# A change to a kernel

A Trainium2 kernel in raw Bass. Each change is traced through the code before it is run; then its result is given, and at the end why.

## The inputs

From the reference program:

~~~python
D_MODEL = 1024
BATCH = 1
SEQ = 128
DEPTH = 2
DEC_BATCH = 1
DEC_SEQ = 512
PAST_LEN = 256
GRID_W = 64
HEAD_DIM = 64
RET_HEADS = 4
RWKV_HEADS = 8
MLSTM_HEADS = 4
RET_W = RET_HEADS * HEAD_DIM
RWKV_W = RWKV_HEADS * HEAD_DIM
MLSTM_W = MLSTM_HEADS * HEAD_DIM
MIX_W = RET_W + RWKV_W + MLSTM_W
RWKV_DECAY_RANK = 64
RWKV_A_RANK = 64
RWKV_GATE_RANK = 128
MLSTM_GATES = 2 * 2 * MLSTM_HEADS
RET_IN = 4 * RET_W
RWKV_IN = 3 * RWKV_W + RWKV_DECAY_RANK + RWKV_A_RANK + RWKV_GATE_RANK
MLSTM_IN = 4 * MLSTM_W + MLSTM_GATES
IN_COLS = RET_IN + RWKV_IN + MLSTM_IN
CHUNK = 128
ROPE_BASE = 10000.0
PEER_HEADS = 8
PEER_NKEYS = 128
PEER_EXPERTS = PEER_NKEYS * PEER_NKEYS
PEER_QDIM = 256
PEER_HALF = PEER_QDIM // 2
PEER_TOPK = 16
PEER_BLOCK = 128
DEEPNORM_ALPHA = (2 * DEPTH) ** 0.25
DEEPNORM_BETA = (8 * DEPTH) ** -0.25
LN_EPS = 1e-5
kernel_name = 'hybrid_ret_rwkv7_mlstm_peer_dit_step'
~~~

The reference program's inputs, by name, type and shape:

~~~text
x_prompt: float32 [1, 128, 1024]
x_sample: float32 [1, 512, 1024]
c: float32 [1, 1024]
state_ret: float32 [1, 2, 2, 4, 64, 64]
state_rwkv: float32 [1, 2, 2, 8, 64, 64]
state_mlstm_c: float32 [1, 2, 2, 4, 64, 64]
state_mlstm_n: float32 [1, 2, 2, 4, 64]
state_mlstm_m: float32 [1, 2, 2, 4]
c_ctx: float32 [1024]
w_mod: float32 [2, 1024, 6144]
b_mod: float32 [2, 6144]
w_in: float32 [2, 1024, 3856]
w_out: float32 [2, 1024, 1024]
ret_decay: float32 [2, 2, 4]
ret_gn: float32 [2, 2, 256]
rwkv_mu: float32 [2, 1792]
rwkv_w0: float32 [2, 2, 512]
rwkv_w_up: float32 [2, 2, 64, 512]
rwkv_a0: float32 [2, 2, 512]
rwkv_a_up: float32 [2, 2, 64, 512]
rwkv_g_up: float32 [2, 128, 512]
rwkv_kk: float32 [2, 512]
rwkv_ka: float32 [2, 512]
rwkv_rk: float32 [2, 512]
rwkv_gn: float32 [2, 2, 512]
mlstm_conv: float32 [2, 3, 512]
mlstm_gate_bias: float32 [2, 2, 2, 4]
mlstm_gn: float32 [2, 2, 256]
ln1: float32 [2, 2, 1024]
ln2: float32 [2, 2, 1024]
peer_wq: float32 [2, 1024, 2048]
peer_keys: float32 [2, 8, 2, 128, 128]
peer_u: float32 [2, 16384, 1024]
peer_v: float32 [2, 16384, 1024]
~~~

## The kernel

This version passes the check below. Parts that the changes do not touch are left out, as marked.

~~~python
from contextlib import ExitStack
import concourse.bass as bass
from concourse import mybir
P = 128
D_MODEL = 1024
KC = D_MODEL // P
NT = 5
TOK = NT * P
LAT = TOK - P
DEPTH = 2
HD = 64
CT_RW = 14
CT = CT_RW + 4
COLS = 1 + P + 1 + LAT + 1
IN = COLS - 2
TM = 1552
ML_V, ML_O, GATES = 1024, 1280, 1536
TOPK = 16
NB = 64
NBATCH = TOK // NB
GRP = 4
NGRP = P // GRP
NPRM = 46
EPS = 1e-5
# ... lines 25 to 30 stand in the diff
ds = bass.ds
def tile(nc, ctx, name, shape, dt=F32):
    return ctx.enter_context(nc.sbuf_tensor(f"{name}_{nc.next_id()}", shape, dt))
class Chain:
    def __init__(self, eng, sem):
        self.eng, self.sem, self.n = eng, sem, 0
    def inc(self, ins):
        self.n += 1
        ins.then_inc(self.sem, 1)
    def sync(self):
        self.eng.wait_ge(self.sem, self.n)
    def __call__(self, ins):
        self.inc(ins)
        self.sync()
class Phase:
    def __init__(self, nc, sems):
        self.nc, self.names, self.ctx = nc, sems.split(), ExitStack()
    def __enter__(self):
        self.s = {n: self.ctx.enter_context(self.nc.semaphore(f"{n}_{self.nc.next_id()}")) for n in self.names}
        return self
    def __exit__(self, *a):
        self.ctx.close()
    def sem(self, n):
        return self.s[n]
    def sb(self, name, shape, dt=F32):
        return tile(self.nc, self.ctx, name, shape, dt)
    def meet(self):
        nums = [h.num for h in self.s.values()]
        self.nc.gpsimd.sem_clear(range(min(nums), max(nums) + 1))
        self.nc.all_engine_barrier()
# ... lines 61 to 65 left out
def of_layer(ap, layer):
    names = " ".join("abcdefg"[:len(ap.shape) - 1])
    rest = names.split()
    return ap[ds(layer, 1)].rearrange(f"l {names} -> (l {rest[0]}) {' '.join(rest[1:])}")
def tile_cols(t):
    return 1 if isinstance(t, int) else t * P + 2
def load_all(nc, loads):
    with Phase(nc, "loaded") as ph:
        with nc.Block() as block:
            @block.sync
            def _(sp):
                for dst, src in loads:
                    sp.dma_start(dst, src).then_inc(ph.sem("loaded"), 16)
                sp.wait_ge(ph.sem("loaded"), 16 * len(loads))
        ph.meet()
def build(nc, D):
    with ExitStack() as ctx:
        def sb(name, shape, dt=F32):
            return tile(nc, ctx, name, shape, dt)
        PS = ctx.enter_context(nc.psum_tensor("PS", [P, 8, 512], F32))
        ident = sb("ident", [P, P])
        ones = sb("ones", [P, P])
        modT = sb("modT", [P, NT, 32])
        grow = sb("grow", [2, 2, D_MODEL])
        selc = sb("selc", [2, 2, P])
        X = D["x_work"]
        load_all(nc, [(ident[:], D["c_ident"]), (ones[:], D["c_ones"]), (selc[:], D["c_selc"]), (X, D["x"])])
        with nc.Fori(0, DEPTH) as layer:
            modulation(nc, D, layer, modT, grow, PS, ident)
            with ExitStack() as mixer:
                def mb(name, shape, dt=F32):
                    return tile(nc, mixer, name, shape, dt)
                B = {"chan": mb("chan", [P, CT, COLS]),
                     "tokm": mb("tokm", [P, NT, TM]),
                     "prm": mb("prm", [P, NPRM])}
                with nc.sbuf_tensor("hT", [P, KC, TOK], F32) as hT:
                    normalise(nc, X, hT, modT, 0, PS, ident)
                    project_in(nc, D, layer, hT, B, PS)
                B["kkn"] = mb("kkn", [P, 4, IN])
                B["gates"] = mb("gates", [P, NT, 16])
                prepare(nc, D, layer, B, PS)
                B["Y"] = mb("Y", [P, NT, D_MODEL])
# ... lines 108 to 119 stand in the diff
    with Phase(nc, "cond_loaded bias_loaded w0_loaded w1_loaded w2_loaded silu_ready w_used rows_ready cols_ready mod_ready") as ph:
        S = ph.sem
        cond = ph.sb("cond", [P, KC, 2])
        scond = ph.sb("scond", [P, KC, 2])
        bmod = ph.sb("bmod", [2, 6 * D_MODEL])
        mrow = ph.sb("mrow", [2, 6 * D_MODEL])
        wm = ph.sb("wm", [P, NW, HALF])
        with nc.Block() as block:
            @block.sync
            def _(sp):
                sp.dma_start(cond[:], D["cond"]).then_inc(S("cond_loaded"), 16)
                sp.dma_start(bmod[:], of_layer(D["b_mod"], layer)).then_inc(S("bias_loaded"), 16)
                for i in range(16):
                    hf, kc = divmod(i, 8)
                    if i >= NW:
                        sp.wait_ge(S("w_used"), i - NW + 1)
                    sp.dma_start(wm[:, i % NW, :], of_layer(D["w_mod"], layer)[kc * P:(kc + 1) * P, hf * HALF:(hf + 1) * HALF]).then_inc(S(f"w{i % NW}_loaded"), 16)
            @block.scalar
            def _(act):
                act.wait_ge(S("cond_loaded"), 16)
                act.activation(scond[:], cond[:], ACT.Silu).then_inc(S("silu_ready"), 1)
            @block.tensor
            def _(pe):
                pe.wait_ge(S("silu_ready"), 1)
                for i in range(16):
                    hf, kc = divmod(i, 8)
                    pe.wait_ge(S(f"w{i % NW}_loaded"), 16 * (i // NW + 1))
# ... lines 147 to 153 left out
                for k, sec in enumerate((0, 1, 3, 4)):
                    for c in range(KC):
                        j = k * KC + c
                        mm = pe.transpose(PS[:, 6, 2 * j:2 * j + 2],
                                          mrow[:, (sec * KC + c) * P:(sec * KC + c + 1) * P], ident[0:2, 0:2])
                mm.then_inc(S("cols_ready"), 1)
            @block.vector
            def _(dve):
                dve.wait_ge(S("bias_loaded"), 16)
                for hf in range(2):
                    dve.wait_ge(S("w_used"), 8 * hf + 8)
                    dve.tensor_tensor(mrow[:, hf * HALF:(hf + 1) * HALF], PS[0:2, 0:6, :].rearrange("p b n -> p (b n)"),
                                      bmod[:, hf * HALF:(hf + 1) * HALF], ALU.add).then_inc(S("rows_ready"), 1)
                dve.wait_ge(S("rows_ready"), 2)
                dve.tensor_copy(grow[:, 0, :], mrow[:, 2 * D_MODEL:3 * D_MODEL]).then_inc(S("mod_ready"), 1)
                dve.tensor_copy(grow[:, 1, :], mrow[:, 5 * D_MODEL:6 * D_MODEL]).then_inc(S("mod_ready"), 1)
                dve.wait_ge(S("cols_ready"), 1)
                cols = PS[:, 6, 0:64].rearrange("p (j c) -> p c j", c=2)
                dve.tensor_copy(modT[:, 0, :], cols[:, 0, :]).then_inc(S("mod_ready"), 1)
                dve.tensor_copy(modT[:, 1:NT, :], bc(cols[:, 1, :], 1, NT - 1)).then_inc(S("mod_ready"), 1)
                dve.wait_ge(S("mod_ready"), 4)
                for c in (8, 24):
                    dve.tensor_scalar(modT[:, :, c:c + 8], modT[:, :, c:c + 8], 1.0, None, ALU.add).then_inc(S("mod_ready"), 1)
                dve.wait_ge(S("mod_ready"), 6)
        ph.meet()
def normalise(nc, X, hT, modT, first, PS, ident):
    with Phase(nc, "x_loaded var_ready root_ready norm_ready turned dve_step done") as ph:
        S = ph.sem
        x = ph.sb("nx", [P, D_MODEL])
        xn = ph.sb("nxn", [P, D_MODEL])
        st = ph.sb("nst", [P, 2, 6])
        mv = ph.sb("nmv", [P, 4])
        with nc.Fori(0, NT) as t:
            with nc.Block() as block:
                @block.sync
                def _(sp):
                    sp.dma_start(x[:], of_layer(X, t)).then_inc(S("x_loaded"), 16)
                @block.vector
                def _(dve):
# ... lines 193 to 198 left out
                    dve.tensor_scalar(mv[:, 2:3], mv[:, 1:2], EPS, None, ALU.add).then_inc(S("var_ready"), 1)
                    dve.wait_ge(S("root_ready"), 1)
                    ch(dve.reciprocal(mv[:, 3:4], mv[:, 2:3]))
                    dve.tensor_scalar(xn[:], x[:], mv[:, 0:1], mv[:, 3:4], ALU.subtract, ALU.mult).then_inc(S("norm_ready"), 1)
                @block.scalar
                def _(act):
                    act.wait_ge(S("var_ready"), 1)
                    act.activation(mv[:, 2:3], mv[:, 2:3], ACT.Sqrt).then_inc(S("root_ready"), 1)
                    act.wait_ge(S("turned"), 1)
                    m = modT[:, ds(t, 1), :].rearrange("p a j -> p (a j)")
                    for k in range(KC):
                        act.activation(hT[:, k, ds(t * P, P)], PS[:, k // 4, (k % 4) * P:(k % 4 + 1) * P], ACT.Identity,
                                       scale=m[:, first + 8 + k:first + 9 + k], bias=m[:, first + k:first + k + 1]).then_inc(S("done"), 1)
                    act.wait_ge(S("done"), KC)
                @block.tensor
                def _(pe):
                    pe.wait_ge(S("norm_ready"), 1)
                    for k in range(KC):
                        mm = pe.transpose(PS[:, k // 4, (k % 4) * P:(k % 4 + 1) * P], xn[:, k * P:(k + 1) * P], ident[:])
                    mm.then_inc(S("turned"), 1)
            ph.meet()
def project_in(nc, D, layer, hT, B, PS):
    chan, tokm, prm = B["chan"], B["tokm"], B["prm"]
    with Phase(nc, "prm_loaded pads_zero wa_loaded wb_loaded acc_ready acc_read ta_loaded tb_loaded tacc_ready tacc_read") as ph:
        S = ph.sem
        wt = ph.sb("wt", [P, 2, KC, P])
# ... lines 225 to 228 left out
        with nc.Block() as block:
            @block.sync
            def _(sp):
                sp.dma_start(prm[:], of_layer(D["prm"], layer)).then_inc(S("prm_loaded"), 16)
                sp.wait_ge(S("prm_loaded"), 16)
                with sp.Fori(0, CT // 2) as i:
                    for b in range(2):
                        sp.wait_ge(S("acc_ready"), i * 2 + b + 1)
                        sp.dma_start(wt[:, b], of_layer(of_layer(D["w_ch"], layer), i * 2 + b)).then_inc(S(WL[b]), 16)
                w_tm = of_layer(D["w_tm"], layer)
                for i, w in enumerate(widths):
                    if i >= 2:
                        sp.wait_ge(S("tacc_ready"), NT * (i - 1))
                    sp.dma_start(wk[:, i % 2, :, 0:w], w_tm[:, :, i * 512:i * 512 + w]).then_inc(S(TL[i % 2]), 16)
            @block.gpsimd
            def _(pool):
                for c in (0, 1 + P, COLS - 1):
                    pool.memset(chan[:, :, c:c + 1], 0.0).then_inc(S("pads_zero"), 1)
                pool.wait_ge(S("pads_zero"), 3)
            @block.tensor
            def _(pe):
                pe.sem_inc(S("acc_ready"), 2)
# ... lines 251 to 270 left out
            def _(act):
                act.sem_inc(S("acc_read"), 4)
                with act.Fori(0, CT // 2) as i:
                    for b in range(2):
                        act.wait_ge(S("acc_ready"), i * 2 + b + 3)
                        act.activation(chan[:, ds(i * 2 + b, 1), P + 2:P + 2 + LAT].rearrange("p a n -> p (a n)"),
                                       PS[:, 2 * b, :], ACT.Copy).then_inc(S("acc_read"), 1)
                        act.activation(chan[:, ds(i * 2 + b, 1), 1:P + 1].rearrange("p a n -> p (a n)"),
                                       PS[:, 2 * b + 1, 0:P], ACT.Copy).then_inc(S("acc_read"), 1)
                act.wait_ge(S("acc_read"), 4 + 2 * CT)
            @block.vector
            def _(dve):
                n = 0
                for i, w in enumerate(widths):
                    for t in range(NT):
                        dve.wait_ge(S("tacc_ready"), n + 1)
                        dve.tensor_copy(tokm[:, t, i * 512:i * 512 + w], PS[:, 4 + n % 4, 0:w]).then_inc(S("tacc_read"), 1)
                        n += 1
                dve.wait_ge(S("tacc_read"), n)
        ph.meet()
def prepare(nc, D, layer, B, PS):
    chan, tokm, prm, kkn, gates = B["chan"], B["tokm"], B["prm"], B["kkn"], B["gates"]
    with Phase(nc, "c_loaded shifted conv_ready silu_done low_done key_ready square_ready sums_ready root_ready z_ready ln_ready dve_step act_step") as ph:
        S = ph.sem
# ... lines 295 to 307 left out
        with nc.Block() as block:
            @block.sync
            def _(sp):
                for dst, src in loads:
                    sp.dma_start(dst, src).then_inc(S("c_loaded"), 16)
            @block.vector
            def _(dve):
# ... lines 315 to 318 left out
                dve.tensor_tensor(rw[:, :, 1:IN + 1], rw[:, :, 1:IN + 1], tmp[:], ALU.add).then_inc(S("shifted"), 1)
# ... lines 320 to 326 left out
                dve.tensor_tensor(t0, t0, t1, ALU.add).then_inc(S("conv_ready"), 1)
                dve.wait_ge(S("c_loaded"), 16 * len(loads))
                dve.tensor_tensor(gates[:], tokm[:, :, GATES:TM], bc(gbias[:], 1, NT), ALU.add).then_inc(S("z_ready"), 1)
# ... lines 330 to 376 left out
            def _(pe):
                pe.wait_ge(S("square_ready"), 1)
                pe.wait_ge(S("c_loaded"), 16 * len(loads))
                for i in range(8):
                    a = (0, 321)[i % 2]
                    n = (321, IN - 321)[i % 2]
                    pe.matmul(PS[:, i, 0:n], blk[:], t2[:, i // 2, a:a + n], start=True, stop=True).then_inc(S("sums_ready"), 1)
        ph.meet()
def rwkv(nc, D, layer, B, PS, ident, ones):
    with ExitStack() as ctx:
        def sb(name, shape, dt=F32):
            return tile(nc, ctx, name, shape, dt)
# ... lines 389 to 402 left out
        with Phase(nc, "zeroed") as ph:
            with nc.Block() as block:
                @block.gpsimd
                def _(pool):
                    pool.memset(W["state"][:], 0.0).then_inc(ph.sem("zeroed"), 1)
                    pool.memset(B["Y"][:], 0.0).then_inc(ph.sem("zeroed"), 1)
                    pool.wait_ge(ph.sem("zeroed"), 2)
# ... lines 410 to 415 left out
def rwkv_tiles(nc, B, W, PS, ident, ones, tiles):
# ... lines 417 to 427 left out
    with Phase(nc, "cur_ready z_ready a_ready vt_turned sg_ready rate_ready vt_ready cum_ready exp_ready feat_ready "
                   "tok_turned tok_ready g_ready g_read l_ready inv_start pow_ready pow_dve pow_act merge_ready merge_act merge_dve "
                   "lm_ready rh_ready rhn_ready sa_ready sas_ready y_ready chunk_done dve_step") as ph:
        S = ph.sem
        with nc.Block() as block:
            @block.scalar
            def _(act):
                for d in range(2):
# ... lines 436 to 438 left out
                    act.activation(low[:], chan[:, 12, ds(c0, P)], ACT.Copy).then_inc(S("cur_ready"), 1)
                    act.activation(v[:], chan[:, 8:12, ds(c0, P)], ACT.Copy).then_inc(S("cur_ready"), 1)
# ... lines 441 to 447 left out
                    act.activation(vt[:], PS[:, 2, :], ACT.Copy).then_inc(S("vt_ready"), 1)
# ... lines 449 to 455 left out
                    act.activation(btk[:], PS[:, 6, :], ACT.Copy).then_inc(S("tok_ready"), 1)
                    act.activation(ktk[:], PS[:, 7, :], ACT.Copy).then_inc(S("tok_ready"), 1)
                    for k in range(3):
                        act.wait_ge(S("pow_ready"), 4 * d + k + 1)
                        act.activation(E[:], bank2(0), ACT.Copy).then_inc(S("pow_act"), 1)
                        act.activation(ET[:], bank2(2), ACT.Copy).then_inc(S("pow_act"), 1)
                    for k in range(3):
                        act.wait_ge(S("merge_ready"), 6 * d + 2 * k + 1)
                        act.activation(E[:], bank2(0), ACT.Copy).then_inc(S("merge_act"), 1)
                    act.wait_ge(S("rh_ready"), d + 1)
                    act.activation(by_parity(RH[:], HD), halves(0), ACT.Copy, scale=-1.0).then_inc(S("rhn_ready"), 1)
                    act.wait_ge(S("sa_ready"), d + 1)
                    act.activation(SA[:], PS[:, 2, :], ACT.Copy).then_inc(S("sas_ready"), 1)
            @block.vector
            def _(dve):
                ch = Chain(dve, S("dve_step"))
                for d in range(2):
# ... lines 473 to 483 left out
                    last = P - 1 if d == 0 else 0
# ... lines 485 to 631 left out
        def sb(name, shape, dt=F32):
            return tile(nc, ctx, name, shape, dt)
# ... lines 634 to 648 left out
                def _(pool):
                    pool.memset(W["state"][:], 0.0).then_inc(S("zeroed"), 1)
                    pool.memset(W["m"][:], 0.0).then_inc(S("zeroed"), 1)
                    pool.memset(W["va"][:], 1.0).then_inc(S("zeroed"), 1)
                    pool.wait_ge(S("zeroed"), 3)
                @block.scalar
                def _(act):
                    act.activation(W["rdec"][:], W["rdec"][:], ACT.Exp).then_inc(S("lg_ready"), 1)
                    act.wait_ge(S("dist_ready"), 1)
                    act.activation(W["wret"][:], W["wret"][:], ACT.Exp).then_inc(S("w_ready"), 1)
                    act.activation(W["fret"][:], W["fret"][:], ACT.Exp).then_inc(S("w_ready"), 1)
                    act.wait_ge(S("w_ready"), 2)
# ... lines 661 to 678 left out
def linear_tiles(nc, B, W, PS, ident, ones, tiles):
# ... lines 680 to 688 left out
    with Phase(nc, "cur_ready v_ready qk_turned qk_ready b_ready diag_ready cb_ready logs_ready w_ready s_ready sc_ready "
                   "sct_turned sct_ready o_ready u_ready chunk_done dve_step") as ph:
        S = ph.sem
        with nc.Block() as block:
            @block.gpsimd
            def _(pool):
                for d in range(2):
                    if d:
                        pool.wait_ge(S("chunk_done"), d)
                    for i, c0 in enumerate((512, ML_V)):
                        pool.tensor_copy(va[:, 4 * i:4 * i + 4, 0:HD], tokm[:, ds(tiles[d], 1), c0:c0 + 256].rearrange("p a (h n) -> p (a h) n", h=4)).then_inc(S("v_ready"), 1)
            @block.scalar
            def _(act):
                for d in range(2):
# ... lines 703 to 707 left out
                    act.activation(qT[:, 2:4, :], chan[:, 14:16, ds(c0, P)], ACT.Copy).then_inc(S("cur_ready"), 1)
                    act.activation(kT[:, 2:4, :], chan[:, 16:18, ds(c0, P)], ACT.Copy).then_inc(S("cur_ready"), 1)
                    act.wait_ge(S("qk_turned"), d + 1)
                    act.activation(qT[:, 0:2, :], heads(4, P)[:, 0:2, :], ACT.Copy).then_inc(S("qk_ready"), 1)
                    act.activation(kT[:, 0:2, :], heads(4, P)[:, 2:4, :], ACT.Copy).then_inc(S("qk_ready"), 1)
                    act.wait_ge(S("logs_ready"), d + 1)
                    act.activation(Dm[:], Dm[:], ACT.Exp).then_inc(S("w_ready"), 1)
                    act.activation(sm[:], sm[:], ACT.Exp).then_inc(S("w_ready"), 1)
                    act.wait_ge(S("sct_turned"), d + 1)
                    act.activation(SCT[:], PS[:, 4:6, :].rearrange("p b (h n) -> p (b h) n", n=P), ACT.Copy).then_inc(S("sct_ready"), 1)
            @block.vector
            def _(dve):
                ch = Chain(dve, S("dve_step"))
                for d in range(2):
# ... lines 722 to 724 left out
                    dve.tensor_tensor(diag[:], bc(ident[:], 1, 4), bc(c[:], 2, P), ALU.mult).then_inc(S("diag_ready"), 1)
# ... lines 726 to 738 left out
                    dve.wait_ge(S("w_ready"), 2 * d + 2)
# ... lines 740 to 751 left out
                    dve.wait_ge(S("o_ready"), d + 1)
# ... lines 753 to 773 left out
            def _(pe):
                for d in range(2):
# ... lines 776 to 802 left out
                    mm.then_inc(S("o_ready"), 1)
# ... lines 804 to 810 left out
def post_norm_dve(dve, S, ch, t, x, st, mv, lnr):
# ... lines 812 to 815 left out
    dve.tensor_scalar(mv[:, 2:3], mv[:, 1:2], EPS, None, ALU.add).then_inc(S("var_ready"), 1)
# ... lines 817 to 820 left out
    dve.tensor_tensor(t[:], t[:], lnr[:, 1, :], ALU.add).then_inc(S("row_ready"), 1)
def mix_out(nc, D, layer, B, X, grow, selc, PS, ident):
    with ExitStack() as ctx:
        def sb(name, shape, dt=F32):
            return tile(nc, ctx, name, shape, dt)
# ... lines 826 to 835 left out
def mix_tile(nc, B, W, X, grow, selc, PS, ident, t, cond):
# ... lines 837 to 839 left out
    with Phase(nc, "x_loaded stored cur_ready rk_ready heads_ready gate_ready gb_ready gbs_ready hvar_ready hroot_ready mix_ready "
                   "turned T_ready out_ready var_ready root_ready row_ready dve_step") as ph:
        S = ph.sem
        with nc.Block() as block:
            @block.sync
            def _(sp):
                sp.dma_start(x[:], of_layer(X, t)).then_inc(S("x_loaded"), 16)
                sp.wait_ge(S("row_ready"), 1)
                sp.dma_start(of_layer(X, t), y[:]).then_inc(S("stored"), 16)
                sp.wait_ge(S("stored"), 16)
            @block.scalar
            def _(act):
                act.activation(W["glow"][:], chan[:, 13, ds(c0, P)], ACT.Copy).then_inc(S("cur_ready"), 1)
                act.activation(v[:], chan[:, 8:12, ds(c0, P)], ACT.Copy).then_inc(S("cur_ready"), 1)
# ... lines 854 to 857 left out
                act.activation(gb[:], PS[:, 4:6, :].rearrange("p b n -> p (b n)"), ACT.Copy).then_inc(S("gbs_ready"), 1)
# ... lines 859 to 861 left out
                act.activation(T[:], PS[:, 6:8, :].rearrange("p b (k n) -> p (b k) n", n=P), ACT.Copy).then_inc(S("T_ready"), 1)
# ... lines 863 to 887 left out
            def _(dve):
# ... lines 889 to 898 left out
                dve.tensor_scalar(W["var"][:], W["var"][:], 1.0 / HD, EPS, ALU.mult, ALU.add).then_inc(S("hvar_ready"), 1)
# ... lines 900 to 919 left out
def route(nc, D, layer, h2T, PS, ident):
    with ExitStack() as ctx:
        def sb(name, shape, dt=F32):
            return tile(nc, ctx, name, shape, dt)
# ... lines 924 to 942 left out
def queries(nc, D, layer, h2T, scores, iota, PS):
    with Phase(nc, "k_loaded wa_loaded wb_loaded acc_ready q_ready s_ready s_read") as ph:
        S = ph.sem
        wt = ph.sb("wt", [P, 2, KC, P])
# ... lines 947 to 949 left out
        with nc.Block() as block:
            @block.sync
            def _(sp):
                sp.dma_start(keys[:], of_layer(D["keys"], layer)).then_inc(S("k_loaded"), 16)
                sp.dma_start(iota[:], D["c_iota"]).then_inc(S("k_loaded"), 16)
                with sp.Fori(0, 8) as i:
                    for b in range(2):
                        sp.wait_ge(S("acc_ready"), i * 2 + b + 1)
                        sp.dma_start(wt[:, b], of_layer(of_layer(D["wq"], layer), i * 2 + b)).then_inc(S(WL[b]), 16)
            @block.tensor
            def _(pe):
                pe.sem_inc(S("acc_ready"), 2)
# ... lines 962 to 977 left out
            def _(act):
                act.sem_inc(S("q_ready"), 4)
                with act.Fori(0, 8) as i:
                    for b in range(2):
                        act.wait_ge(S("acc_ready"), i * 2 + b + 3)
                        act.wait_ge(S("s_ready"), i * 2 + b + 1)
                        act.activation(qT[:, b, P:TOK], PS[:, 2 * b, :], ACT.Copy).then_inc(S("q_ready"), 1)
                        act.activation(qT[:, b, 0:P], PS[:, 2 * b + 1, 0:P], ACT.Copy).then_inc(S("q_ready"), 1)
            @block.vector
            def _(dve):
                dve.sem_inc(S("s_read"), 4)
                dve.sem_inc(S("s_ready"), 2)
# ... lines 990 to 997 left out
def top_tile(nc, ph, K, scores, slots, iota, PS, ident, t):
    S = ph.sem
    NEG = -3.0e38
    with nc.Block() as block:
        @block.scalar
        def _(act):
            act.activation(K["s"][:], scores[:, ds(t, 1), :, :].rearrange("p a g n -> p (a g) n"), ACT.Copy).then_inc(S("cur_ready"), 1)
            act.wait_ge(S("e_ready"), 1)
            act.activation(K["tv"][:], K["tv"][:], ACT.Exp).then_inc(S("exp_ready"), 1)
            act.wait_ge(S("turned"), 1)
            act.activation(slots[:, :, ds(t * P, P)], PS[:, 0, 0:3 * P].rearrange("p (a n) -> p a n", a=3), ACT.Copy).then_inc(S("done"), 1)
            act.wait_ge(S("done"), 1)
        @block.vector
        def _(dve):
            ch = Chain(dve, S("dve_step"))
            def top16(src, work, val, idx, n):
# ... lines 1014 to 1018 left out
                for g in range(n):
                    ch.inc(dve.match_replace(work[:, g, :], val[:, g, 0:8], src[:, g, :], NEG))
# ... lines 1021 to 1031 left out
            ch(dve.tensor_tensor(K["cand"][:].rearrange("p h (i j) -> p h i j", i=TOPK),
                                 bc(v2[:, :, 0, :], 3, TOPK), bc(v2[:, :, 1, :], 2, TOPK), ALU.add))
            top16(K["cand"], K["cand2"], K["tv"], K["ti"], 8)
            ch.inc(dve.tensor_copy(K["sum"][:], K["tv"][:, :, 0]))
            ch.inc(dve.tensor_scalar(K["hi"][:], K["ti"][:], 4, None, ALU.logical_shift_right))
            ch(dve.tensor_scalar(K["lo"][:], K["ti"][:], 15, None, ALU.bitwise_and))
            dve.tensor_tensor(K["tv"][:], K["tv"][:], bc(K["sum"][:], 2, TOPK), ALU.subtract).then_inc(S("e_ready"), 1)
            ch.inc(dve.tensor_copy(K["hl"][:, 0], K["hi"][:]))
            ch(dve.tensor_copy(K["hl"][:, 1], K["lo"][:]))
            i2 = K["if"][:].rearrange("p (h x) k -> p h x k", x=2)
            one4 = K["one"][:].rearrange("p (h k) r -> p h k r", h=8)
            for x in range(2):
                ch(dve.tensor_tensor(K["one"][:], bc(K["hl"][:, x].rearrange("p h k -> p (h k)"), 2, TOPK), bc(iota[:, 0:TOPK], 1, P), ALU.is_equal))
                ch(dve.tensor_tensor(one4, one4, bc(i2[:, :, x, :], 2, TOPK), ALU.mult))
                ch(dve.tensor_reduce(K["sl"][:, x, :], K["one"][:], AX, ALU.add))
            dve.wait_ge(S("exp_ready"), 1)
            ch(dve.tensor_reduce(K["sum"][:], K["tv"][:], AX, ALU.add))
# ... lines 1049 to 1051 left out
        def _(pe):
            pe.wait_ge(S("slots_ready"), 1)
            for i in range(3):
                mm = pe.transpose(PS[:, 0, i * P:(i + 1) * P], K["sl"][:, i, :], ident[:])
            mm.then_inc(S("turned"), 1)
    ph.meet()
def spread(nc, D, ph, cur, A, Bh, Wt, slots, iota, PS, n):
    S = ph.sem
    with nc.Block() as block:
        @block.scalar
        def _(act):
            act.activation(cur[:], slots[:, :, ds(n * NB, NB)], ACT.Copy).then_inc(S("cur_ready"), 1)
            for q in range(NB // 4):
                act.wait_ge(S("w_ready"), q + 1)
                act.activation(Wt[:, :, 4 * q:4 * q + 4], PS[:, q % 8, :].rearrange("p (t e) -> p e t", t=4), ACT.Copy).then_inc(S("w_read"), 1)
        @block.vector
        def _(dve):
            dve.wait_ge(S("cur_ready"), 1)
            for t in range(NB):
                if t % 8 == 0:
                    dve.tensor_tensor(Bh[:, t:t + 8, :], bc(cur[:, 1, t:t + 8], 2, P), bc(iota[:], 1, 8), ALU.is_equal).then_inc(S("b_ready"), 1)
                if t >= 16 and t % 4 == 0:
                    dve.wait_ge(S("w_ready"), t // 4 - 3)
                dve.tensor_scalar(A[:, t % 16, :], iota[:], cur[:, 0, t:t + 1], cur[:, 2, t:t + 1], ALU.is_equal, ALU.mult).then_inc(S("a_ready"), 1)
        @block.tensor
        def _(pe):
            for t in range(NB):
                if t % 8 == 0:
                    pe.wait_ge(S("b_ready"), t // 8 + 1)
                if t >= 32 and t % 4 == 0:
                    pe.wait_ge(S("w_read"), t // 4 - 7)
                pe.wait_ge(S("a_ready"), t + 1)
                mm = pe.matmul(PS[:, (t // 4) % 8, (t % 4) * P:(t % 4 + 1) * P], A[:, t % 16, :], Bh[:, t, :], start=True, stop=True)
                if t % 4 == 3:
                    mm.then_inc(S("w_ready"), 1)
        @block.sync
        def _(sp):
            sp.wait_ge(S("w_read"), NB // 4)
# ... lines 1090 to 1166 stand in the diff
            return tile(nc, ctx, name, shape, dt)
        W = {n: sb("f_" + n, s) for n, s in {"x": [P, D_MODEL], "y": [P, D_MODEL], "ln": [P, 2, D_MODEL], "st": [P, 2, 6], "mv": [P, 4]}.items()}
        load_all(nc, [(W["ln"][:], row_bc(D["ln2"], layer))])
        finish_tile(nc, W, ffn, X, grow, selc, PS, 0, 0)
        with nc.Fori(1, NT) as t:
            finish_tile(nc, W, ffn, X, grow, selc, PS, t, 1)
def finish_tile(nc, W, ffn, X, grow, selc, PS, t, cond):
    x, y = W["x"], W["y"]
    with Phase(nc, "x_loaded gb_ready var_ready root_ready row_ready stored dve_step") as ph:
        S = ph.sem
        with nc.Block() as block:
            @block.sync
            def _(sp):
                sp.dma_start(x[:], of_layer(X, t)).then_inc(S("x_loaded"), 16)
                sp.wait_ge(S("row_ready"), 1)
                sp.dma_start(of_layer(X, t), y[:]).then_inc(S("stored"), 16)
                sp.wait_ge(S("stored"), 16)
            @block.tensor
            def _(pe):
                for i in range(2):
                    mm = pe.matmul(PS[:, i, :], selc[:, cond, :], grow[:, 1, i * 512:(i + 1) * 512], start=True, stop=True)
                mm.then_inc(S("gb_ready"), 1)
            @block.scalar
            def _(act):
                act.wait_ge(S("var_ready"), 1)
                act.activation(W["mv"][:, 2:3], W["mv"][:, 2:3], ACT.Sqrt).then_inc(S("root_ready"), 1)
            @block.vector
            def _(dve):
                ch = Chain(dve, S("dve_step"))
                dve.wait_ge(S("gb_ready"), 1)
                f = ffn[:, ds(t, 1), :].rearrange("p a n -> p (a n)")
                ch(dve.tensor_tensor(y[:], f, PS[:, 0:2, :].rearrange("p b n -> p (b n)"), ALU.mult))
                dve.wait_ge(S("x_loaded"), 16)
                ch(dve.scalar_tensor_tensor(y[:], x[:], ALPHA, y[:], ALU.mult, ALU.add))
                post_norm_dve(dve, S, ch, y, x, W["st"], W["mv"], W["ln"])
        ph.meet()
def constants(np):
# ... lines 1204 to 1227 left out
    C["c_cos"] = np.cos(ang).reshape(NT - 1, P, 32).transpose(1, 0, 2)
    C["c_sin"] = np.sin(ang).reshape(NT - 1, P, 32).transpose(1, 0, 2)
    return {n: np.ascontiguousarray(a, dtype=np.float32) for n, a in C.items()}
def layouts(np, I):
    L = DEPTH
    def cols(a, n):
        return a.reshape(L, n, P).transpose(0, 2, 1)
    A = {}
    A["x"] = np.concatenate([I["x_prompt"].reshape(1, P, D_MODEL), I["x_sample"].reshape(NT - 1, P, D_MODEL)])
# ... lines 1237 to 1267 left out
def kernel(**inputs):
# ... lines 1269 to 1274 left out
    D = {n: nc.dram_tensor(n, a.shape, F32, kind="ExternalInput").ap() for n, a in arrays.items()}
    D |= {n: nc.dram_tensor(n, s, F32).ap() for n, s in SCRATCH.items()}
    D |= {n: nc.dram_tensor(n, s, F32, kind="ExternalOutput").ap() for n, s in OUTS.items()}
# ... lines 1278 to 1285 left out
~~~

## The check

Each version is built for the chip and then run in the instruction-level simulator with its race detector on. The run must end, and the outputs must be finite and agree with the reference within bounds. A version can fail by a data race, a semaphore race, a deadlock, NaN or inf, wrong values, a read of memory that it has not written, or a refusal by the build. The simulator fills memory that was never written with NaN and refuses most reads of bytes that still belong to an earlier tile.

## Change 1, to the kernel above

~~~diff
--- before.py
+++ after.py
@@ -25,6 +25,7 @@
 ALPHA = (2 * DEPTH) ** 0.25
 F32 = mybir.dt.float32
 U32 = mybir.dt.uint32
+F32R = mybir.dt.float32r
 ALU = mybir.AluOpType
 ACT = mybir.ActivationFunctionType
 AX = mybir.AxisListType.X
@@ -108,12 +109,16 @@
                 rwkv(nc, D, layer, B, PS, ident, ones)
                 linear(nc, D, layer, B, PS, ident, ones)
                 mix_out(nc, D, layer, B, X, grow, selc, PS, ident)
-            with nc.sbuf_tensor("h2T", [P, KC, TOK], F32) as h2T:
-                normalise(nc, X, h2T, modT, 16, PS, ident)
-                route(nc, D, layer, h2T, PS, ident)
-                with nc.sbuf_tensor("ffn", [P, NT, D_MODEL], F32) as ffn:
-                    experts(nc, D, layer, h2T, ffn, PS)
-                    finish(nc, D, layer, ffn, X, grow, selc, PS)
+            with ExitStack() as ex:
+                hh, hl = tile(nc, ex, "hh", [P, KC, TOK], F32R), tile(nc, ex, "hl", [P, KC, TOK], F32R)
+                with ExitStack() as choice:
+                    h2T = tile(nc, choice, "h2T", [P, KC, TOK])
+                    normalise(nc, X, h2T, modT, 16, PS, ident)
+                    route(nc, D, layer, h2T, PS, ident)
+                    split_rows(nc, h2T, hh, hl, PS)
+                ffn = tile(nc, ex, "ffn", [P, NT, D_MODEL])
+                experts(nc, D, layer, hh, hl, ffn, PS)
+                finish(nc, D, layer, ffn, X, grow, selc, PS)
         load_all(nc, [(D["y"], X)])
 def modulation(nc, D, layer, modT, grow, PS, ident):
     NW, HALF = 3, 3 * D_MODEL
@@ -1090,77 +1095,153 @@
             sp.dma_start(of_layer(D["wts"], n), Wt[:]).then_inc(S("stored"), 16)
             sp.wait_ge(S("stored"), 16)
     ph.meet()
-def experts(nc, D, layer, h2T, ffn, PS):
-    with Phase(nc, "u0_loaded u1_loaded v0_loaded v1_loaded g0_loaded g1_loaded acc_zero h_ready h_read act_ready w_ready o_ready o_read") as ph:
+def split_rows(nc, src, hi, lo, PS):
+    with Phase(nc, "hi_ready lo_ready") as ph:
+        with nc.Block() as block:
+            @block.scalar
+            def _(act):
+                for k in range(KC):
+                    act.activation(hi[:, k, :], src[:, k, :], ACT.Copy).then_inc(ph.sem("hi_ready"), 1)
+            @block.vector
+            def _(dve):
+                for k in range(KC):
+                    dve.wait_ge(ph.sem("hi_ready"), k + 1)
+                    dve.tensor_tensor(lo[:, k, :], src[:, k, :], hi[:, k, :].bitcast(F32), ALU.subtract).then_inc(ph.sem("lo_ready"), 1)
+                dve.wait_ge(ph.sem("lo_ready"), KC)
+        ph.meet()
+def experts(nc, D, layer, hh, hl, ffn, PS):
+    SEMS = ("u0_loaded u1_loaded v0_loaded v1_loaded g_loaded uhi_ready u_split vhi_ready v_split h_ready gelu_ready "
+            "wf_ready whi_ready w_split o_ready o_read")
+    with Phase(nc, SEMS) as ph:
         S = ph.sem
-        u = ph.sb("u", [P, 2, GRP, KC, P])
-        v = ph.sb("v", [P, 2, GRP, D_MODEL])
-        g = ph.sb("g", [P, 2, NBATCH, GRP, NB])
-        ge = ph.sb("ge", [P, 2, TOK])
-        w = ph.sb("w", [P, GRP, TOK])
+        u = ph.sb("u", [P, 2, KC * P])
+        uh, ul = ph.sb("uh", [P, 2, KC, P], F32R), ph.sb("ul", [P, 2, KC, P], F32R)
+        v = ph.sb("v", [P, 2, D_MODEL])
+        vh, vl = ph.sb("vh", [P, GRP, D_MODEL], F32R), ph.sb("vl", [P, GRP, D_MODEL], F32R)
+        g = ph.sb("g", [P, NBATCH, GRP, NB])
+        ge, wf = ph.sb("ge", [P, 2, TOK]), ph.sb("wf", [P, 2, TOK])
+        wh, wl = ph.sb("wh", [P, GRP, TOK], F32R), ph.sb("wl", [P, GRP, TOK], F32R)
+        ut, pv, wts = of_layer(D["ut"], layer), of_layer(D["pv"], layer), D["wts"]
+        OT = 2 * NT
         with nc.Block() as block:
+            @block.sync
+            def _(sp):
+                with sp.Fori(0, NGRP) as i:
+                    for e in range(GRP):
+                        if e == 0:
+                            sp.wait_ge(S("wf_ready"), i * GRP + 2)
+                            sp.dma_start(g[:], wts[:, :, ds(i * GRP, GRP), :].rearrange("n p e t -> p n e t")).then_inc(S("g_loaded"), 16)
+                        sp.wait_ge(S("u_split"), i * GRP + e + 1)
+                        sp.dma_start(u[:, e % 2, :], of_layer(ut, i)[:, e, :]).then_inc(S(f"u{e % 2}_loaded"), 16)
+                        sp.wait_ge(S("v_split"), i * GRP + e + 1)
+                        sp.dma_start(v[:, e % 2, :], pv[:, ds(i * GRP + e, 1), :].rearrange("p a n -> p (a n)")).then_inc(S(f"v{e % 2}_loaded"), 16)
+            @block.tensor
+            def _(pe):
+                def hidden(i, e):
+                    pe.wait_ge(S("u_split"), i * GRP + e + 3)
+                    pe.wait_ge(S("gelu_ready"), (i * GRP + e) * 2 + 2)
+                    b, n = e % 2, 0
+                    for k in range(KC):
+                        for wt, x in ((uh, hh), (uh, hl), (ul, hh)):
+                            pe.matmul(PS[:, 2 * b, :], wt[:, b, k, :], x[:, k, P:TOK], start=(n == 0), stop=(n == 3 * KC - 1))
+                            mm = pe.matmul(PS[:, 2 * b + 1, 0:P], wt[:, b, k, :], x[:, k, 0:P], start=(n == 0), stop=(n == 3 * KC - 1))
+                            n += 1
+                    mm.then_inc(S("h_ready"), 1)
+                def outputs(i):
+                    pe.wait_ge(S("w_split"), i * GRP + GRP + 2)
+                    pe.wait_ge(S("v_split"), i * GRP + GRP + 2)
+                    for o in range(OT):
+                        pe.wait_ge(S("o_read"), i * OT + 1 + (o - 3 if o >= 4 else 0))
+                        n, cols = 0, slice((o % 2) * 512, (o % 2 + 1) * 512)
+                        for e in range(GRP):
+                            toks = slice((o // 2) * P, (o // 2 + 1) * P)
+                            for wt, x in ((wh, vh), (wh, vl), (wl, vh)):
+                                mm = pe.matmul(PS[:, 4 + o % 4, :], wt[:, e, toks], x[:, e, cols], start=(n == 0), stop=(n == 3 * GRP - 1))
+                                n += 1
+                        mm.then_inc(S("o_ready"), 1)
+                hidden(0, 0)
+                with pe.Fori(0, NGRP - 1) as i:
+                    for e in range(1, GRP):
+                        hidden(i, e)
+                    hidden(i + 1, 0)
+                    outputs(i)
+                for e in range(1, GRP):
+                    hidden(NGRP - 1, e)
+                outputs(NGRP - 1)
+            @block.scalar
+            def _(act):
+                def u_hi(i, e):
+                    act.wait_ge(S(f"u{e % 2}_loaded"), i * 32 + 16 * (e // 2) + 16)
+                    act.wait_ge(S("h_ready"), i * GRP + e + 1)
+                    act.activation(uh[:, e % 2].rearrange("p k n -> p (k n)"), u[:, e % 2, :], ACT.Copy).then_inc(S("uhi_ready"), 1)
+                def step(i, e, last=False):
+                    if not last:
+                        u_hi(i + (e + 1) // GRP, (e + 1) % GRP)
+                    act.wait_ge(S("h_ready"), i * GRP + e + 3)
+                    act.wait_ge(S("wf_ready"), i * GRP + e + 1)
+                    b = e % 2
+                    act.activation(ge[:, b, P:TOK], PS[:, 2 * b, :], ACT.Gelu).then_inc(S("gelu_ready"), 1)
+                    act.activation(ge[:, b, 0:P], PS[:, 2 * b + 1, 0:P], ACT.Gelu).then_inc(S("gelu_ready"), 1)
+                    act.wait_ge(S(f"v{b}_loaded"), i * 32 + 16 * (e // 2) + 16)
+                    act.wait_ge(S("o_ready"), i * OT + 1)
+                    act.activation(vh[:, e, :], v[:, b, :], ACT.Copy).then_inc(S("vhi_ready"), 1)
+                    act.wait_ge(S("wf_ready"), i * GRP + e + 3)
+                    act.activation(wh[:, e, :], wf[:, b, :], ACT.Copy).then_inc(S("whi_ready"), 1)
+                act.sem_inc(S("gelu_ready"), 4)
+                u_hi(0, 0)
+                step(0, 0)
+                with act.Fori(0, NGRP - 1) as i:
+                    for e in range(1, GRP):
+                        step(i, e)
+                    step(i + 1, 0)
+                for e in range(1, GRP):
+                    step(NGRP - 1, e, last=(e == GRP - 1))
             @block.gpsimd
             def _(pool):
-                pool.memset(ffn[:], 0.0).then_inc(S("acc_zero"), 1)
-                pool.wait_ge(S("acc_zero"), 1)
+                pool.memset(ffn[:], 0.0).then_inc(S("o_read"), 1)
+                pool.sem_inc(S("h_ready"), 2)
+                pool.sem_inc(S("o_ready"), 1)
+            @block.vector
+            def _(dve):
+                def u_lo(i, e):
+                    dve.wait_ge(S("uhi_ready"), i * GRP + e + 1)
+                    b = e % 2
+                    dve.tensor_tensor(ul[:, b].rearrange("p k n -> p (k n)"), u[:, b, :], uh[:, b].rearrange("p k n -> p (k n)").bitcast(F32),
+                                      ALU.subtract).then_inc(S("u_split"), 1)
+                def add_outputs(i):
+                    dve.wait_ge(S("o_read"), i * OT + 1)
+                    for o in range(OT):
+                        dve.wait_ge(S("o_ready"), i * OT + o + 2)
+                        acc = ffn[:, o // 2, (o % 2) * 512:(o % 2 + 1) * 512]
+                        dve.tensor_tensor(acc, acc, PS[:, 4 + o % 4, :], ALU.add).then_inc(S("o_read"), 1)
+                def step(i, e, last=False):
+                    b = e % 2
+                    if not last:
+                        u_lo(i + (e + 1) // GRP, (e + 1) % GRP)
+                    if e == 0 and not isinstance(i, int):
+                        add_outputs(i - 1)
+                    dve.wait_ge(S("gelu_ready"), (i * GRP + e) * 2 + 6)
+                    dve.wait_ge(S("g_loaded"), i * 16 + 16)
+                    dve.wait_ge(S("w_split"), i * GRP + e + 1)
+                    dve.tensor_tensor(wf[:, b, :].rearrange("p (n t) -> p n t", t=NB), ge[:, b, :].rearrange("p (n t) -> p n t", t=NB),
+                                      g[:, :, e, :], ALU.mult).then_inc(S("wf_ready"), 1)
+                    dve.wait_ge(S("vhi_ready"), i * GRP + e + 1)
+                    dve.tensor_tensor(vl[:, e, :], v[:, b, :], vh[:, e, :].bitcast(F32), ALU.subtract).then_inc(S("v_split"), 1)
+                    dve.wait_ge(S("whi_ready"), i * GRP + e + 1)
+                    dve.tensor_tensor(wl[:, e, :], wf[:, b, :], wh[:, e, :].bitcast(F32), ALU.subtract).then_inc(S("w_split"), 1)
+                for name in ("u_split", "v_split", "wf_ready", "w_split"):
+                    dve.sem_inc(S(name), 2)
+                u_lo(0, 0)
+                step(0, 0)
+                with dve.Fori(0, NGRP - 1) as i:
+                    for e in range(1, GRP):
+                        step(i, e)
+                    step(i + 1, 0)
+                for e in range(1, GRP):
+                    step(NGRP - 1, e, last=(e == GRP - 1))
+                add_outputs(NGRP - 1)
+                dve.wait_ge(S("o_read"), NGRP * OT + 1)
         ph.meet()
-        with nc.Fori(0, NGRP // 2) as i:
-            with nc.Block() as block:
-                @block.sync
-                def _(sp):
-                    for b in range(2):
-                        sp.dma_start(u[:, b], of_layer(of_layer(D["ut"], layer), i * 2 + b)).then_inc(S(f"u{b}_loaded"), 16)
-                        sp.dma_start(g[:, b], D["wts"][:, :, ds((i * 2 + b) * GRP, GRP), :].rearrange("n p e t -> p n e t")).then_inc(S(f"g{b}_loaded"), 16)
-                        sp.dma_start(v[:, b], of_layer(D["pv"], layer)[:, ds((i * 2 + b) * GRP, GRP), :]).then_inc(S(f"v{b}_loaded"), 16)
-                @block.tensor
-                def _(pe):
-                    for b in range(2):
-                        pe.wait_ge(S(f"u{b}_loaded"), 16)
-                        for e in range(GRP):
-                            n = b * GRP + e
-                            if n >= 2:
-                                pe.wait_ge(S("h_read"), 2 * n - 2)
-                            for k in range(KC):
-                                pe.matmul(PS[:, 2 * (n % 2), :], u[:, b, e, k, :], h2T[:, k, P:TOK], start=(k == 0), stop=(k == KC - 1))
-                                mm = pe.matmul(PS[:, 2 * (n % 2) + 1, 0:P], u[:, b, e, k, :], h2T[:, k, 0:P], start=(k == 0), stop=(k == KC - 1))
-                            mm.then_inc(S("h_ready"), 1)
-                        pe.wait_ge(S("w_ready"), GRP * (b + 1))
-                        pe.wait_ge(S(f"v{b}_loaded"), 16)
-                        for o in range(2 * NT):
-                            n = b * 2 * NT + o
-                            if n >= 4:
-                                pe.wait_ge(S("o_read"), n - 3)
-                            for e in range(GRP):
-                                mm = pe.matmul(PS[:, 4 + n % 4, :], w[:, e, (o // 2) * P:(o // 2 + 1) * P], v[:, b, e, (o % 2) * 512:(o % 2 + 1) * 512],
-                                               start=(e == 0), stop=(e == GRP - 1))
-                            mm.then_inc(S("o_ready"), 1)
-                @block.scalar
-                def _(act):
-                    for n in range(2 * GRP):
-                        act.wait_ge(S("h_ready"), n + 1)
-                        if n >= 2:
-                            act.wait_ge(S("w_ready"), n - 1)
-                        act.activation(ge[:, n % 2, P:TOK], PS[:, 2 * (n % 2), :], ACT.Gelu).then_inc(S("h_read"), 1)
-                        act.activation(ge[:, n % 2, 0:P], PS[:, 2 * (n % 2) + 1, 0:P], ACT.Gelu).then_inc(S("h_read"), 1)
-                @block.vector
-                def _(dve):
-                    for b in range(2):
-                        dve.wait_ge(S(f"g{b}_loaded"), 16)
-                        for e in range(GRP):
-                            n = b * GRP + e
-                            dve.wait_ge(S("h_read"), 2 * n + 2)
-                            if b:
-                                dve.wait_ge(S("o_ready"), 2 * NT)
-                            dve.tensor_tensor(w[:, e, :].rearrange("p (n t) -> p n t", t=NB), ge[:, n % 2, :].rearrange("p (n t) -> p n t", t=NB),
-                                              g[:, b, :, e, :], ALU.mult).then_inc(S("w_ready"), 1)
-                        for o in range(2 * NT):
-                            n = b * 2 * NT + o
-                            dve.wait_ge(S("o_ready"), n + 1)
-                            acc = ffn[:, o // 2, (o % 2) * 512:(o % 2 + 1) * 512]
-                            if b:
-                                dve.wait_ge(S("o_read"), 2 * NT)
-                            dve.tensor_tensor(acc, acc, PS[:, 4 + n % 4, :], ALU.add).then_inc(S("o_read"), 1)
-            ph.meet()
 def finish(nc, D, layer, ffn, X, grow, selc, PS):
     with ExitStack() as ctx:
         def sb(name, shape, dt=F32):
~~~

### Trace

1. Hunks in order.
   - Hunk one adds the dtype name `F32R`.
   - Hunk two (`build`) replaces the nested h2T/ffn scopes. `hh` and `hl` ([P,8,640] F32R) are held outside, `h2T` lives only through `normalise`, `route` and `split_rows`, and `ffn` is allocated afterwards.
   - Hunk three adds `split_rows` (semaphores hi_ready, lo_ready). It rewrites `experts` from a barrier per two groups into one block with a Fori per engine.
   - The new buffers are u, uh, ul, v (two slots each), vh, vl, wh, wl (four slots), g (one slot), and ge, wf (two slots).
   - Hidden products use PSUM banks 0-3 and outputs use banks 4-7. There are 16 semaphores.

2. Does `split_rows` read anything unwritten? ACT writes `hi[:, k, :]` from `src`, which `normalise` filled before its `ph.meet()`. DVE waits `hi_ready >= k + 1`, and then writes `lo`. The final `lo_ready >= KC` covers all eight. Each is SBUF to SBUF, and the bitcast keeps four bytes. Those lines settle the split.

3. Space in `experts`, per partition.
   - u, uh and ul take 8 KiB each, 24 in all.
   - v takes 8, vh and vl 32, g 10, ge and wf 10, wh and wl 20. That makes 104 KiB.
   - hh and hl take 40, and ffn takes 20. The outer tiles ident, ones, modT, grow and selc take about 11.
   - The total is 175 KiB against about 208 usable. In `route` the growth is 40 KiB, and its tile list is left out, so that total cannot be formed.

4. Operands: each matmul pairs F32R with F32R, and an output of 512 fp32 columns fills exactly one bank. The Trainium skill's PSUM page limits a matmul output to one bank, and `PS[:, 2 * b, :]`, `PS[:, 2 * b + 1, 0:P]` and `PS[:, 4 + o % 4, :]` keep to that. The two hidden groups open at once sit in different banks, so neither start clears the other's bits.

5. Starting values: DVE adds 2 to u_split, v_split, wf_ready and w_split. ACT adds 4 to gelu_ready. Pool adds 2 to h_ready, 1 to o_ready, and 1 to o_read on completion of the memset. Could a PE increment of h_ready meet the wait meant for Pool's?
   - `u_hi(0, 0)` waits h_ready >= 1.
   - PE's first hidden product waits u_split >= 3, which follows that uhi. Pool's increment therefore comes before PE's.
   - For o_ready, PE's outputs wait v_split >= 6, behind vhi, which waited o_ready >= 1. That is ordered too.

6. Slot reuse, with m = 4i + e.
   - The u load waits u_split >= m + 1, so splits 0..m-2 are done and slot m % 2 is free.
   - The v load has the same form with v_split.
   - `u_hi` waits h_ready >= m + 1, so hidden m-2 is finished with uh. ul follows through uhi_ready.
   - ge reuse waits wf_ready >= m + 1, and wf reuse waits w_split >= m + 1.
   - vh waits o_ready >= 10i + 1, the end of the previous group's outputs. wh, vl and wl come after it by vhi and whi. These counts all agree.

7. Output banks: at o = 4 PE waits o_read >= 10i + 2, the read of o = 0 in bank 4. At o = 9 it waits 10i + 7, the read of o = 5 in bank 5. At the group start it waits 10i + 1, all earlier reads. DVE's `add_outputs` waits 10i + o + 2, which is output o complete. In `step(i + 1, 0)` DVE adds group i before its gelu wait, while ACT is waiting on o_ready, so that pair moves forward. The last group is added after the loop.

8. Is g's single slot protected? Sync, at e == 0, does `sp.wait_ge(S("wf_ready"), i * GRP + 2)`. For i = 0 it needs 2, met by `sem_inc`. For i = 1 it needs 6, which is 2 plus wf of m = 0, 1, 2, 3. The memory is safe. What remains is whether this wait can be met, since the u load of m = 4 stands behind it on the same queue.

9. First trips. Sync loads g(0), u(0), v(0), u(1), v(1). ACT does uhi(0), and DVE does ul(0). ACT's step(0,0) does uhi(1), then gelu(0) once hidden(0) is done, then vhi(0), and whi(0) after wf(0). DVE's step(0,0) does ul(1), wf(0), vl(0), wl(0). u(2) needs u_split >= 3, reached at once, and v(2) needs v_split >= 3 after vl(0). Steps 1 and 2 move the same way, and u(3) is loaded and split in step 2.

10. Step 3, i = 0, e = 3 (in the Fori body, `last` False).
    - ACT begins with `u_hi(i + (e + 1) // GRP, (e + 1) % GRP)`, which is `u_hi(1, 0)`. Its first wait is `u0_loaded >= 1 * 32 + 0 + 16 = 48`.
    - Group 0 gives u0_loaded 16 at e = 0 and 32 at e = 2. The third 16 comes only from Sync's u load at i = 1, e = 0.
    - Sync issues that load after `wf_ready >= 6` and the g load.
    - wf_ready stands at 2 + 3 = 5. The sixth increment is DVE's wf(3).
    - wf(3) waits `gelu_ready >= 3 * 2 + 6 = 12`. ACT has given 4 + 6 = 10, and gelu(3) stands in step(0,3) after the `u_hi(1, 0)` on which ACT is blocked.

11. Is there a way out of this ring? DVE's own step 3 also begins with `u_lo(1, 0)`, waiting uhi_ready >= 5, before it reaches wf(3). DVE is therefore stuck twice. No other engine increments wf_ready, u0_loaded or gelu_ready. PE can finish hidden(0,3), but then hidden(1,0) waits u_split >= 7 (2 + 5 splits) and only 6 exist. All four engines stop, and Sync remains at its wait. Timing does not matter, because each wait sits in program order ahead of the increment that the next one needs.

12. Weighing: the ring Sync (wf_ready 6) → DVE wf(3) → ACT gelu(3) → ACT uhi(4) → Sync u(4) is certain on every schedule, in the first group. An SBUF overrun inside the omitted `route` would come earlier, at build, but nothing printed shows it. No data race or semaphore race was found in the new counts. The forecast is that the run stops in `experts` of the first layer, waiting for ever.

Verdict before the run: it deadlocks (chance of passing: 3 in 100).

### Result

The version deadlocked.

~~~text
DeadlockException: Deadlock detected!
simulate(): machine quiescent with 6 timeline(s) still parked — deadlock:
  Core 0: SP waits for DVE, DVE waits for ACT, ACT waits for SP.
  The program has branches, so an instruction said to be still to come may never run.
  Core 0: SP is stuck at I-7790 (FusedRegOps, just before kernel.py:1133): wf_ready_6191 (Sem147) is 5 and must be >= 6. DVE I-7173 (EventSemaphore, just before kernel.py:1209) adds 2 on each pass of its loop, and DVE is stuck in that loop at I-7241; 8 more instructions would add to it.
  Core 0: DVE is stuck at I-7241 (TensorTensor, kernel.py:1209): uhi_ready_6185 (Sem153) is 4 and must be >= 5. ACT I-7023 (Activation, kernel.py:1176) adds 1 on each pass of its loop, and ACT is stuck in that loop at I-7810; 7 more instructions would add to it.
  Core 0: ACT is stuck at I-7810 (FusedRegOps, just before kernel.py:1176): u0_loaded_6180 (Sem158) is 32 and must be >= 48. SP I-6236 (DMACopy, kernel.py:1135) adds 16 on each pass of its loop, and SP is stuck in that loop at I-7790; 1 more instruction would add to it.
  Core 0: PE is stuck at I-7804 (FusedRegOps, just before kernel.py:1146): u_split_6186 (Sem152) is 6 and must be >= 7. DVE I-7171 (EventSemaphore) adds 2 on each pass of its loop, and DVE is stuck in that loop at I-7241; 8 more instructions would add to it.
  ... the rest is left out
~~~

## Trying a fix

Steps 10 and 11 found this ring: SP's `wf_ready` is 5 of 6, DVE's `uhi_ready` 4 of 5, ACT's `u0_loaded` 32 of 48; PE follows at `u_split` 6 of 7. The message is cut. The fault is the g wait standing before the look-ahead u load; swapping them frees all four.

~~~diff
--- before.py
+++ after.py
@@ -1129,9 +1129,9 @@
                 with sp.Fori(0, NGRP) as i:
                     for e in range(GRP):
+                        sp.wait_ge(S("u_split"), i * GRP + e + 1)
+                        sp.dma_start(u[:, e % 2, :], of_layer(ut, i)[:, e, :]).then_inc(S(f"u{e % 2}_loaded"), 16)
                         if e == 0:
                             sp.wait_ge(S("wf_ready"), i * GRP + 2)
                             sp.dma_start(g[:], wts[:, :, ds(i * GRP, GRP), :].rearrange("n p e t -> p n e t")).then_inc(S("g_loaded"), 16)
-                        sp.wait_ge(S("u_split"), i * GRP + e + 1)
-                        sp.dma_start(u[:, e % 2, :], of_layer(ut, i)[:, e, :]).then_inc(S(f"u{e % 2}_loaded"), 16)
                         sp.wait_ge(S("v_split"), i * GRP + e + 1)
                         sp.dma_start(v[:, e % 2, :], pv[:, ds(i * GRP + e, 1), :].rearrange("p a n -> p (a n)")).then_inc(S(f"v{e % 2}_loaded"), 16)
~~~

u(4) now waits only for `u_split` 5, already reached, so ACT splits it, runs gelu(3), and DVE's wf(3) brings `wf_ready` to 6 before g is overwritten. v(4) and u(5), queued behind g, are first needed in step 4, after wf(3). No count or space changes. The later handovers at the group boundary recount without a ring. What remains is a hidden fault in the split-precision values or in code the deadlock kept from running. Chance of passing: 88 in 100.

The patched version passed the check.

The run confirms that u(4) before the g wait opens the ring, and the whole kernel passes; it was not run on a chip. The patch cures the fault: counts, the single g slot and the look-ahead stay, and no wait is added. At each later group's e = 0 the v load still queues behind the g wait, as in the change. It does not need that order, and could move ahead too.

## Why change 1 failed

The rule comes from the code: an engine runs its own program in order, and the prefetch of u(m+1) precedes gelu(m), which wf(m) needs, on ACT and wf(m) itself on DVE, so the u load must not wait for wf(m).

Before the change g had two slots, the loads of a trip stood behind no wait, and `ph.meet()` closed each trip.

A chip would hang too (not run): the Trainium skill's page on debugging hangs names an unsatisfiable set of semaphore waits as a cause.

The trace in hindsight. The forecast of a deadlock was right. Step 10 decided it, by setting the first wait of `u_hi(1, 0)` against the u load behind Sync's g wait; steps 8 and 11 hold with it.

Step 12 draws the ring through gelu(3), while DVE is parked earlier, at the `uhi_ready` wait that step 11 names. Both routes lead to ACT.

The room in `route` rested on left-out lines in steps 3 and 12; the build got through, which settles it. The failing run never reached the output products that step 7 counts, nor the counts of steps 5 and 6 beyond group 0, but the patched version keeps those waits and passed.

To carry over. When barriers between groups give way to one load queue with prefetch, take each wait on that queue and check that neither the engine that must satisfy it, nor any engine which that one waits for, first needs a load queued behind it. Here the wait that frees the single g slot stood ahead of the u load that the prefetch needs.
